# Modulated norm, gated convolution, top-k indexed attention, and output projection

A Trainium2 kernel in raw Bass, and a series of changes to it. Each change is traced through the code, then its result is given.

The kernel streams `w_ada` through four `wa` buffers to build a scale and shift, normalizes and modulates `xin` into `xT`, and multiplies it by 37 projection units taken from two `raw` buffers, each operand being split into a high and a low part. The units feed a gated convolution, an index-score selection of 256 keys and eight attention heads, after which gated outputs go through `w_out` and a final norm. SP issues the loads and stores, TensorE the matmuls into PSUM, ScalarE the copies, activations and exponentials, VectorE the sums, maxima and thresholds, and GpSimd the low parts of the weights and the convolution arithmetic. Each engine runs its own program, and explicit counting semaphores order every hand-over between engines, every buffer reuse and dependent work on one engine.

## The inputs

The reference program's inputs, by name, type and shape:

~~~text
x: float32 [1, 1024, 1024]
c: float32 [1, 1024]
positions: int32 [1, 1024]
w_ada: float32 [1024, 3072]
b_ada: float32 [3072]
norm_in: float32 [1024]
w_in: float32 [1024, 4680]
conv_w: float32 [3, 512]
conv_b: float32 [512]
gn_conv: float32 [512]
gn_attn: float32 [512]
w_out: float32 [1024, 1024]
norm_f: float32 [1024]
~~~

## The kernel

This version passes the check below. Parts that the changes do not touch are left out, as marked.

~~~python
from contextlib import ExitStack
import numpy as np
import concourse.bass as bass
from concourse import mybir
P = 128
D = 1024
S = 1024
KT = D // P
NB = S // P
HD = 64
NH = 8
NIH = 8
NT = 4
ROPE = 16
TOPK = 256
ROUND = 8
HALF = 512
EPS = 1e-6
IDX_SCALE = float(HD) ** -0.5 * float(NIH) ** -0.5
ATT_SCALE = float(HD) ** -0.5
TAKEN = -3.0e38
FUTURE = -3.3e38
BIG = 1.0e30
MAGIC = 1.5 * 2.0 ** 23
PI = 3.1415925
# ... lines 26 to 29 left out
ALU = mybir.AluOpType
ACT = mybir.ActivationFunctionType
V_C, V_NORM, V_BSH, V_BSC = 0, 8, 16, 24
V_CW, V_CB, V_GC, V_GA = 32, 44, 48, 52
V_FREQ, V_SIGN, V_EPS, V_COLS = 56, 57, 58, 64
def two_pi_parts():
    left, parts = 2 * np.pi, []
    for _ in range(3):
        m, e = np.frexp(left)
        parts.append(float(np.round(m * 256) / 256 * 2.0 ** e))
        left -= parts[-1]
    return parts + [float(left)]
UNITS = ([("ik", 0)] + [("aq", t) for t in range(NT)] + [("iq", t) for t in range(NT)]
         + [("ak", t) for t in range(NT)] + [("av", t) for t in range(NT)]
         + [(s, t) for t in range(NT) for s in ("cc", "cu", "cb", "cz")] + [("az", t) for t in range(NT)])
NU = len(UNITS)
UNIT = {u: n for n, u in enumerate(UNITS)}
STARTS = {s: 512 * i for i, s in enumerate(("cb", "cc", "cu", "cz", "aq", "ak", "av", "az", "iq"))}
NRAW = 2
# ... lines 49 to 66 left out
SCHEDULE = schedule()
EARLY = UNIT[("av", 0)]
SPLITS = {("unit", UNIT[("iq", 1)]): "aq", ("unit", UNIT[("ak", 1)]): "iq", ("unit", UNIT[("cc", 0)]): "ak"}
SCORES_IN = {UNIT[("ak", 3)]: (2, 8), UNIT[("av", 0)]: (4, 0), UNIT[("av", 1)]: (6, 0)}
HL_POOL = (2, 5)
IDX_BLOCKS = range(TOPK // P, NB)
NI = len(IDX_BLOCKS)
HALVINGS = 10
SUMS_AFTER = {2: 0, 4: 1, 6: 2, 7: 3}
NPROB = 3
Y_ORDER = [(0, 0), (1, 0), (0, 1), (1, 1)] + [(b, part) for b in range(2, NB) for part in range(2)]
Y_AT = {y: n for n, y in enumerate(Y_ORDER)}
PV_LAG = 2
OUT_TILES = {1: (3,), 2: (4,), 3: (5,), 4: (6,), 5: (7,), 6: (0, 1), 7: (2,)}
def build(nc, a):
    with ExitStack() as ctx:
        base = 16512
        used = [0]
        def at(name, shape, dt, kb):
            off = base + int(kb * 1024)
            assert off % 32 == 0
            return nc.alloc_sbuf_tensor_at(name, shape, dt, offset=off)
        def sem(name):
            return ctx.enter_context(nc.semaphore(name))
        arena = ctx.enter_context(nc.sbuf_tensor("arena", [P, 207 * 256], F32))
# ... lines 92 to 133 left out
        T = {"iq": Tiq, "aq": Taqk, "ak": Taqk}
# ... lines 135 to 145 left out
        V = at("V", [P, NB, NT, 3 * HD], F32, 113)
# ... lines 147 to 174 left out
        ps = ctx.enter_context(nc.psum_tensor("ps", [P, 8, HALF], F32))
        def two(b):
            return ps[:, b:b + 2, :].rearrange("p b n -> p (b n)")
        dx = nc.dram_tensor("rope_x", [3, NH, ROPE, S], F32).ap()
        dp = nc.dram_tensor("rope_partner", [3, NH, ROPE, S], F32).ap()
        dr = nc.dram_tensor("rope_rotated", [3, NH, ROPE, S], F32).ap()
        dqk = nc.dram_tensor("qk_halves", [2, 2, NT, P, S], F32).ap()
# ... lines 182 to 221 left out
        SECT = {"aq": 0, "iq": 1, "ak": 2}
        NBOUNCE = 6
        def score_of(i):
            o = (i * (i + 1) // 2 - 3) * P
            return score[:, o:o + (i + 1) * P]
        def bias_of(i):
            o = (i * (i + 1) // 2) * P
            return bias[:, o:o + (i + 1) * P]
        def rows(h):
            return slice(HD * (h % 2), HD * (h % 2) + HD)
        def chunks(sb):
            return [(j, max(0, j - 4 * sb)) for j in range(4 * sb + 4)]
        MAXIMA, SUMS = -1, -2
        ST = []
# ... lines 236 to 244 left out
        ST_AT = {u[:3]: n for n, u in enumerate(ST)}
        PV = [u for u in ST if u[1] >= 0]
        PV_AT = {u[:3]: n for n, u in enumerate(PV)}
        def section_low(engine, waits, sec, t):
            m = NT * SECT[sec] + t
            waits.wait_ge(s_splH, m + 1)
            engine.tensor_tensor(hlL[m % 2][:], T[sec][:, t, :], hlH[m % 2][:].bitcast(F32),
                                 ALU.subtract).then_inc(s_splL, 1)
        def low_h(engine, waits, kt, done):
            waits.wait_ge(s_h, kt + 1)
            waits.wait_ge(s_hH, kt + 1)
            engine.tensor_tensor(hL[:, kt, :], xT[:, kt, :], hH[:, kt, :].bitcast(F32), ALU.subtract).then_inc(done, 1)
        block = ctx.enter_context(nc.Block())
        @block.sync
        def _(sp):
            sp.dma_start(vec[:], a["vecs"]).then_inc(s_const, 16)
            sp.dma_start(identF[:], a["ident_f"]).then_inc(s_const, 16)
            sp.dma_start(pairs[:], a["pairs"]).then_inc(s_const, 16)
            sp.dma_start(identB[:], a["ident_b"]).then_inc(s_const, 16)
            def load(n):
                if NRAW <= n < NU + NRAW:
                    sp.wait_ge(s_wL, n - NRAW + 1)
                if n == 0:
                    sp.dma_start(raw[:, 0, :, 0:72], a["w_ik"]).then_inc(s_raw[0], 16)
                else:
                    sp.dma_start(raw[:, n % NRAW, :, :], a["w_units"][n - 1]).then_inc(s_raw[n % NRAW], 16)
            w_ada = a["w_ada"].rearrange("(k p) n -> k p n", p=P)
            for kt in range(KT):
                if kt == 4:
                    for t in range(NB):
                        sp.dma_start(xin[:, t, :], a["x"][0, P * t:P * t + P, :]).then_inc(s_x[t], 16)
                if kt >= 4:
                    sp.wait_ge(s_acc, kt - 3)
                sp.dma_start(wa[kt % 4][:], w_ada[kt, :, 0:2 * D]).then_inc(s_wa[kt % 4], 16)
                if kt in (4, 5):
                    load(kt - 4)
            load(NRAW)
            sp.wait_ge(s_hL, KT - len(HL_POOL))
            sp.wait_ge(s_hLp, len(HL_POOL))
            sp.dma_start(posi[:], a["positions"][0:1, :].broadcast_to([P, S])).then_inc(s_pos, 16)
            def rope_out(sec):
                sp.wait_ge(s_evac, UNIT[(sec, NT - 1)] + 1)
                k = SECT[sec]
                for odd in range(2):
                    b = HD * odd
                    for (lo, n, dst, to) in ((0, 16, dx, 0), (0, 8, dp, 8), (8, 8, dp, 0)):
                        sp.dma_start(dst[k, odd::2, to:to + n, :].rearrange("t r s -> r t s"),
                                     T[sec][b + lo:b + lo + n, :, :]).then_inc(s_bounce, 16)
                sp.wait_ge(s_bounce, 16 * NBOUNCE * (k + 1) + 32 * k)
                sp.wait_ge(s_back, 16 if k == 0 else 16 + 32 * k)
                sp.dma_start(cx[:], dx[k].rearrange("h r s -> (h r) s")).then_inc(s_cx, 16)
                sp.dma_start(cs[:], dp[k].rearrange("h r s -> (h r) s")).then_inc(s_cx, 16)
            def rope_back(sec):
                k = SECT[sec]
                sp.wait_ge(s_rot, k + 2)
                sp.dma_start(dr[k].rearrange("h r s -> (h r) s"), cx[:]).then_inc(s_bounce, 32)
                sp.wait_ge(s_bounce, (16 * NBOUNCE + 32) * (k + 1))
                for odd in range(2):
                    sp.dma_start(T[sec][HD * odd:HD * odd + ROPE, :, :],
                                 dr[k, odd::2, :, :].rearrange("t r s -> r t s")).then_inc(s_back, 16)
            def spill(sec):
                for t in range(NT):
                    m = NT * SECT[sec] + t
                    sp.wait_ge(s_splH, m + 1)
                    sp.wait_ge(s_splL, m + 1)
                    for half, src in enumerate((hlH[m % 2], hlL[m % 2])):
                        if sec == "iq":
                            for odd in range(2):
                                sp.dma_start(iqs[HD * half:HD * half + HD, 2 * t + odd, :].bitcast(F32),
                                             src[HD * odd:HD * odd + HD, :].bitcast(F32)).then_inc(s_spill[m % 2], 16)
                        else:
                            sp.dma_start(dqk[("aq", "ak").index(sec), half, t], src[:].bitcast(F32)).then_inc(s_spill[m % 2], 32)
            for kind, n in SCHEDULE:
                if kind != "unit":
                    continue
                if 1 <= n < NU - NRAW:
                    load(n + NRAW)
                if UNITS[n] == ("aq", 0):
                    sp.wait_ge(s_evac, 1)
                    sp.wait_ge(s_tab, 1)
                    sp.dma_start(cx[0:16, :], Tik[0:16, :]).then_inc(s_cx, 16)
                    sp.dma_start(cs[0:8, :], Tik[8:16, :]).then_inc(s_cx, 16)
                    sp.dma_start(cs[8:16, :], Tik[0:8, :]).then_inc(s_cx, 16)
                    sp.wait_ge(s_rot, 1)
                    sp.dma_start(Tik[0:16, :], cx[0:16, :]).then_inc(s_back, 16)
                if UNITS[n] == ("aq", 2):
                    sp.wait_ge(s_kiH, 1)
                    sp.dma_start(iks1[HD:P, :].bitcast(F32), iks1[0:HD, :].bitcast(F32)).then_inc(s_kidup, 16)
# ... lines 333 to 346 left out
            for h in range(NH):
                if h == 2:
                    sp.wait_ge(s_unit, NU)
                if h >= 3:
                    sp.wait_ge(s_st, PV_AT[(h - 3, 1, NB - 1)] + 1)
# ... lines 352 to 357 left out
                if h == 2:
                    for ct in range(KT):
                        sp.dma_start(wo[:, ct, :], a["w_out"][P * ct:P * ct + P, :]).then_inc(s_wo, 16)
                if h >= 4:
                    for kt in (2 * h - 8, 2 * h - 7):
# ... lines 363 to 366 left out
            sp.dma_start(bgate[:], a["b_gate"].rearrange("(o n) -> o n", o=1).broadcast_to([P, D])).then_inc(s_bg, 16)
            sp.wait_ge(s_pv, len(PV))
            sp.dma_start(normf[:], a["norm_f"].rearrange("(o n) -> o n", o=1).broadcast_to([P, D])).then_inc(s_nf, 16)
            for b in range(2):
                sp.dma_start(xe[:, b, :], a["x"][0, P * b:P * b + P, :]).then_inc(s_xe[b], 16)
            for b in range(NB):
                sp.wait_ge(s_fin, b + 1)
                sp.dma_start(a["out"][0, P * b:P * b + P, :], oe[:, b % 2, :]).then_inc(s_out[b % 2], 16)
                if b + 2 < NB:
                    sp.wait_ge(s_res, b + 1)
                    sp.dma_start(xe[:, b % 2, :], a["x"][0, P * (b + 2):P * (b + 3), :]).then_inc(s_xe[b % 2], 16)
            for i in range(2):
                sp.wait_ge(s_out[i], 16 * (NB // 2))
        @block.tensor
        def _(pe):
# ... lines 382 to 441 left out
            for kind, n in SCHEDULE:
# ... lines 443 to 449 left out
                elif kind == "vt":
                    pe.wait_ge(s_evac, UNIT[("av", n)] + 1)
                    if n == 0:
                        pe.wait_ge(s_relu, 8 * len(IDX_BLOCKS))
                    if n >= 2:
                        pe.wait_ge(s_v, n - 1)
# ... lines 456 to 484 left out
            def st_slot(u):
                if u == 0:
                    pe.wait_ge(s_cvd, NT)
                if u >= 2:
                    hh, sb, j, _ = ST[u - 2]
                    if sb == MAXIMA:
                        pe.wait_ge(s_mrow, hh + 1)
                    elif sb == SUMS:
                        pe.wait_ge(s_yln, 2 * hh + j + 1)
                    else:
                        pe.wait_ge(s_exp, PV_AT[(hh, sb, j)] + 1)
                return 4 + u % 2
            def maxima(h):
                bank = st_slot(ST_AT[(h, -1, 0)])
                pe.wait_ge(s_mp, h + 1)
                pe.transpose(ps[0:16, bank, :].bitcast(BF16)[:, 0:P], mparts[:], identB[:]).then_inc(s_mt, 1)
# ... lines 501 to 517 left out
            def values(k):
                h, sb, j, c = PV[k]
                pe.wait_ge(s_exp, k + 1)
                if j == 0 and 2 * h + sb >= 2:
                    pe.wait_ge(s_o, 2 * h + sb - 1)
                w = V[:, j, h // 2, HD * (h % 2):HD * (h % 2) + P]
                pe.matmul(ps[:, 6 + sb, P * c:HALF], w, prob[:, k % NPROB, P * c:HALF], start=(j == 0),
                          stop=(j == 4 * sb + 3), skip_group_check=True).then_inc(s_pv, 1)
            def group_sums(t):
                pe.wait_ge(s_ysq, t + 1)
                for half in range(2):
                    bank = st_slot(ST_AT[(t, SUMS, half)])
                    pe.matmul(ps[:, bank, :], pairs[:], ysq[:, HALF * half:HALF * half + HALF], start=True,
                              stop=True).then_inc(s_yss, 1)
            def gate_rows():
                pe.wait_ge(s_gacc, KT)
                pe.wait_ge(s_onesq, 1)
                pe.wait_ge(s_mx, NB * NH)
                for half in range(2):
                    mm = pe.matmul(ps[:, 2 + half, :], onesq[:], gate[:, HALF * half:HALF * half + HALF], start=True, stop=True)
                mm.then_inc(s_gp, 1)
            pe.wait_ge(s_vones, 5)
            pe.wait_ge(s_mask, len(IDX_BLOCKS))
            for x in range(NB):
                logits(0, x)
# ... lines 543 to 581 left out
            for b in range(2, NB):
                pe.wait_ge(s_og, b - 1)
                out_part(b, 0)
                out_part(b, 1)
        @block.scalar
        def _(act):
            A = nc.scalar.activation
# ... lines 589 to 597 left out
            for kt in range(KT):
                act.wait_ge(s_xtp, kt + 1)
                A(xT[:, kt, :], two(2 * (kt % 4)), ACT.Copy).then_inc(s_xt, 1)
            def split_high(n):
                act.wait_ge(s_raw[n % NRAW], 16 * (n // NRAW + 1))
                if n >= 2:
                    act.wait_ge(s_unit, n - 1)
                m = 72 if n == 0 else P
                A(wH[:, n % 2, :, 0:m], raw[:, n % NRAW, :, 0:m], ACT.Copy).then_inc(s_wH, 1)
            split_high(0)
            split_high(1)
            for kt in range(KT):
                act.wait_ge(s_h, kt + 1)
                A(hH[:, kt, :], xT[:, kt, :], ACT.Copy).then_inc(s_hH, 1)
            act.wait_ge(s_red, 1)
            A(tabS[:], ang[:], ACT.Sin).then_inc(s_trig, 1)
            A(turns[:], ang[:], ACT.Abs).then_inc(own_act, 1)
            act.wait_ge(s_red, 2)
            A(tabC[:], turns[:], ACT.Sin).then_inc(s_trig, 1)
            def evacuate(n):
                sec, t = UNITS[n]
                act.wait_ge(s_unit, n + 1)
                src = two(2 * (n % 2))
                if sec == "ik":
                    A(Tik[0:72, :], src[0:72, :], ACT.Copy).then_inc(s_evac, 1)
                elif sec in SECT:
                    if sec == "ak" and t == 0:
                        act.wait_ge(s_splL, NT)
                    A(T[sec][:, t, :], src, ACT.Copy).then_inc(s_evac, 1)
                elif sec == "av":
                    if t == 0:
                        act.wait_ge(s_idx, NIH * len(IDX_BLOCKS))
                    if t >= 2:
                        act.wait_ge(s_vt, t - 1)
                    A(vst[:, t % 2, :], src, ACT.Copy).then_inc(s_evac, 1)
                elif sec == "cc":
                    if t >= 1:
                        act.wait_ge(s_cvs, t)
                    A(convc[:], src, ACT.Copy).then_inc(s_evac, 1)
                elif sec == "cu":
                    A(convu[:], src, ACT.Copy).then_inc(s_evac, 1)
                elif sec == "cb":
                    if t == 0:
                        act.wait_ge(s_splL, 3 * NT)
                    else:
                        act.wait_ge(s_cvn, t)
                    A(convb[:], src, ACT.Copy).then_inc(s_evac, 1)
                elif sec == "cz":
                    if t == 0:
                        act.wait_ge(s_spill[0], 16 * 24)
                        act.wait_ge(s_spill[1], 16 * 24)
                    A(yconv[:, t, :], src, ACT.Silu).then_inc(s_evac, 1)
                elif sec == "az":
                    A(azs[:, t, :], src, ACT.Silu).then_inc(s_evac, 1)
            def taps(t):
                act.wait_ge(s_cvs, t + 1)
                A(conv0[:], convs[:, 2:2 + S], ACT.Identity, bias=vec[:, V_CB + t:V_CB + t + 1],
                  scale=vec[:, V_CW + 8 + t:V_CW + 9 + t]).then_inc(s_cvt, 1)
                A(conv1[:], convs[:, 1:1 + S], ACT.Copy, scale=vec[:, V_CW + 4 + t:V_CW + 5 + t]).then_inc(s_cvt, 1)
                act.wait_ge(s_cvy, 2 * t + 1)
                A(conv1[:], convs[:, 0:S], ACT.Copy, scale=vec[:, V_CW + t:V_CW + 1 + t]).then_inc(s_cvt, 1)
            for kind, n in SCHEDULE:
                if kind == "unit":
                    evacuate(n)
                    if n + 2 < NU and n != EARLY:
                        split_high(n + 2)
                    sec, t = UNITS[n]
                    if sec == "cb":
                        taps(t)
                    if sec == "cz":
                        act.wait_ge(s_cvy, 2 * t + 2)
                        A(conv0[:], convb[:], ACT.Square).then_inc(s_cvq, 1)
                    if UNITS[n] == ("aq", 1):
                        act.wait_ge(s_back, 16)
# ... lines 672 to 692 left out
                    A(conv1[:], conv1[:], ACT.Exp, scale=-0.5).then_inc(s_cvr, 1)
                if (kind, n) in SPLITS:
                    sec = SPLITS[(kind, n)]
                    for t in range(NT):
                        m = NT * SECT[sec] + t
                        if t == 0:
                            act.wait_ge(s_back, 16 + 32 * (SECT[sec] + 1))
                        if m >= 2:
                            act.wait_ge(s_spill[m % 2], 64 * (m // 2))
                        A(hlH[m % 2][:], T[sec][:, t, :], ACT.Copy).then_inc(s_splH, 1)
            def exps(h):
                for sb in range(2):
                    if sb == 1 and h in OUT_TILES:
                        act.wait_ge(s_wo, 16 * KT)
                        for ct in OUT_TILES[h]:
                            A(hH[:, ct, :], wo[:, ct, :], ACT.Copy).then_inc(s_woH, 1)
                    for j, c in chunks(sb):
                        k = PV_AT[(h, sb, j)]
                        act.wait_ge(s_st, k + 1)
                        if k == 0:
                            act.wait_ge(s_vt, NT)
                        if k >= NPROB:
                            act.wait_ge(s_pv, k - NPROB + 1)
                        A(prob[:, k % NPROB, P * c:HALF], ps[:, 4 + ST_AT[(h, sb, j)] % 2, P * c:HALF], ACT.Exp,
                          scale=ATT_SCALE).then_inc(s_exp, 1)
            def pair_rstd(t):
                for half in range(2):
                    act.wait_ge(s_yss, 2 * t + half + 1)
                    z = ysq[:, HALF * half:HALF * half + HALF]
                    A(z, ps[:, 4 + ST_AT[(t, SUMS, half)] % 2, :], ACT.Ln, scale=1.0 / HD,
                      bias=vec[:, V_EPS:V_EPS + 1]).then_inc(s_yln, 1)
                for half in range(2):
                    z = ysq[:, HALF * half:HALF * half + HALF]
                    act.wait_ge(s_yln, 2 * t + half + 1)
                    A(z, z, ACT.Exp, scale=-0.5).then_inc(s_yrs, 1)
            def high(b, part):
                if b >= 2:
                    act.wait_ge(s_op, b - 1)
                if part:
                    act.wait_ge(s_ya, NT)
                A(yH[b % 2][:, NT * part:NT * part + NT, :], (yconv, ya)[part][:, :, P * b:P * b + P], ACT.Copy).then_inc(s_yH, 1)
# ... lines 734 to 743 left out
            for b in range(NB):
                if b + 2 < NB:
                    high(b + 2, 0)
                    high(b + 2, 1)
                act.wait_ge(s_res, b + 1)
                if b >= 2:
                    act.wait_ge(s_out[b % 2], 16 * (b // 2))
                A(oe[:, b % 2, :], te[:, b % 2, :], ACT.Square, accum_out=fin[:, b:b + 1]).then_inc(s_fsq, 1)
                act.wait_ge(s_fv, b + 1)
                A(finr[:, b:b + 1], fin[:, b:b + 1], ACT.Sqrt).then_inc(s_fs, 1)
        @block.vector
        def _(dve):
            v = nc.vector
            chain = [0]
            def link(ins):
                chain[0] += 1
                ins.then_inc(own_dve, 1)
                dve.wait_ge(own_dve, chain[0])
            v.memset(onesF[:], 1.0).then_inc(s_ones, 1)
            for r in range(ROUND):
                v.memset(ramp[:, r:r + 1], float(r)).then_inc(s_ones, 1)
            dve.wait_ge(s_csilu, 1)
            def ada_sum(kt):
                dve.wait_ge(s_wa[kt % 4], 16 * (kt // 4 + 1))
                if kt == 0:
                    v.tensor_scalar(acc[:], wa[0][:], csilu[:, 0:1], None, ALU.mult).then_inc(s_acc, 1)
                else:
                    dve.wait_ge(s_acc, kt)
                    v.scalar_tensor_tensor(acc[:], wa[kt % 4][:], csilu[:, kt:kt + 1], acc[:], ALU.mult, ALU.add).then_inc(s_acc, 1)
            for kt in range(4):
                ada_sum(kt)
            dve.wait_ge(s_sumsq, NB)
            v.tensor_scalar(sumsq, sumsq, 1.0 / D, EPS, ALU.mult, ALU.add).then_inc(s_var, 1)
            dve.wait_ge(s_std, 1)
            link(v.reciprocal(rstd, rstd))
            for t in range(NB):
                v.tensor_scalar(xin[:, t, :], xin[:, t, :], rstd[:, t:t + 1], None, ALU.mult).then_inc(s_xn, 1)
            for kt in range(4, KT):
                ada_sum(kt)
            dve.wait_ge(s_modp, 1)
            v.tensor_tensor(shift, ps[:, 0, 0:KT], vec[:, V_BSH:V_BSH + KT], ALU.add)
            link(v.tensor_tensor(amp, ps[:, 0, KT:2 * KT], vec[:, V_BSC:V_BSC + KT], ALU.add))
            link(v.scalar_tensor_tensor(amp, amp, 1.0, vec[:, V_NORM:V_NORM + KT], ALU.add, ALU.mult))
            for kt in range(KT + 1):
                if kt < KT:
                    dve.wait_ge(s_xt, kt + 1)
                    v.tensor_scalar(xT[:, kt, :], xT[:, kt, :], amp[:, kt:kt + 1], shift[:, kt:kt + 1], ALU.mult, ALU.add).then_inc(s_h, 1)
                if kt >= 1 and kt - 1 not in HL_POOL:
                    low_h(v, dve, kt - 1, s_hL)
            dve.wait_ge(s_pos, 16)
# ... lines 794 to 797 left out
            for part in two_pi_parts():
                link(v.scalar_tensor_tensor(ang[:], turns[:], -part, ang[:], ALU.mult, ALU.add))
            v.tensor_scalar(ang[:], ang[:], PI, -PI, ALU.min, ALU.max).then_inc(s_red, 1)
            dve.wait_ge(own_act, 1)
            v.tensor_scalar(turns[:], turns[:], -1.0, float(np.pi / 2), ALU.mult, ALU.add).then_inc(s_red, 1)
            dve.wait_ge(s_trig, 2)
            v.tensor_scalar(tabS[:], tabS[:], vec[:, V_SIGN:V_SIGN + 1], None, ALU.mult).then_inc(s_tab, 1)
            dve.wait_ge(s_tab, 1)
            def rotate(k, n, count):
                dve.wait_ge(s_cx, count)
                v.tensor_tensor(cx[0:n, :], cx[0:n, :], tabC[0:n, :], ALU.mult)
                link(v.tensor_tensor(cs[0:n, :], cs[0:n, :], tabS[0:n, :], ALU.mult))
                v.tensor_tensor(cx[0:n, :], cx[0:n, :], cs[0:n, :], ALU.add).then_inc(s_rot, 1)
            rotate(0, ROPE, 48)
            dve.wait_ge(s_iwt, 1)
# ... lines 813 to 829 left out
            for i in IDX_BLOCKS:
                n = (i + 1) * P
                for h in range(NIH):
# ... lines 833 to 836 left out
                    else:
                        dve.wait_ge(s_score, u)
                        v.scalar_tensor_tensor(score_of(i), relu[:, u % 2, 0:n], wsgn[:, i, h:h + 1], score_of(i),
                                               ALU.mult, ALU.add).then_inc(s_score, 1)
                b = i - IDX_BLOCKS[0]
                dve.wait_ge(s_score, NIH * (b + 1))
                v.tensor_reduce(lo[:, b:b + 1], score_of(i), mybir.AxisListType.X, ALU.min).then_inc(s_range, 1)
                v.tensor_reduce(step[:, b:b + 1], score_of(i), mybir.AxisListType.X, ALU.max).then_inc(s_range, 1)
            def find_threshold():
# ... lines 846 to 850 left out
                with dve.Fori(0, HALVINGS):
                    v.tensor_tensor(cand, lo, step, ALU.add).then_inc(s_halve, 1)
                    dve.wait_ge(s_halve, 1)
                    for b, i in enumerate(IDX_BLOCKS):
# ... lines 855 to 861 left out
                    v.tensor_tensor(count, good, step, ALU.mult).then_inc(s_halve, 1)
                    v.scalar_tensor_tensor(good, good, -TAKEN, cand, ALU.mult, ALU.add).then_inc(s_halve, 1)
                    dve.wait_ge(s_halve, NI + 4)
                    v.tensor_tensor(lo, lo, count, ALU.add).then_inc(s_halve, 1)
                    v.tensor_tensor(hi, hi, good, ALU.min).then_inc(s_halve, 1)
                    v.tensor_scalar(step, step, 0.5, None, ALU.mult).then_inc(s_halve, 1)
                    dve.wait_ge(s_halve, NI + 7)
                    dve.sem_clear(s_halve)
            def take_above():
                for b, i in enumerate(IDX_BLOCKS):
# ... lines 872 to 876 left out
                    dve.wait_ge(s_count, 2 * b + 1)
                    v.scalar_tensor_tensor(score_of(i), above[:, 0:n], TAKEN, score_of(i), ALU.mult, ALU.add).then_inc(s_count, 1)
                dve.wait_ge(s_count, 2 * NI)
                v.tensor_scalar(need, count, -1.0, float(TOPK), ALU.mult, ALU.add).then_inc(s_need, 1)
                dve.wait_ge(s_most, 1)
                link(v.tensor_scalar(most, most, 1.0 / ROUND, 0.5 - 0.5 / ROUND, ALU.mult, ALU.add))
# ... lines 883 to 906 left out
            for i in IDX_BLOCKS:
                top_keys(i)
            dve.wait_ge(s_mask, len(IDX_BLOCKS))
            dve.wait_ge(s_vones, 5)
            def row_max(h, x):
                i = NB - 1 - x
                u = NB * h + x
                dve.wait_ge(s_lg, u + 1)
                if u == NB * h:
                    if h >= 1:
                        dve.wait_ge(s_mp, h)
                src = two(2 * (u % 2))[:, 0:(i + 1) * P]
                v.tensor_tensor_reduce(src, src, bias_of(i), 1.0, -3.0e38, ALU.add, ALU.max, mx[:, i:i + 1]).then_inc(s_mx, 1)
            def max_parts(h):
                dve.wait_ge(s_mx, NB * (h + 1))
                if h >= 1:
                    dve.wait_ge(s_mt, h)
                link(v.tensor_scalar(mparts[:, 0:NB], mx[:], -1.0, None, ALU.mult))
                v.scalar_tensor_tensor(mparts[:, NB:2 * NB], mx[:], -1.0, mparts[:, 0:NB], ALU.mult, ALU.subtract).then_inc(s_mp, 1)
            def max_rows(h):
                dve.wait_ge(s_mt, h + 1)
                if h == 0:
                    dve.wait_ge(s_delta, 16)
                if h >= 2:
                    dve.wait_ge(s_st, PV_AT[(h - 2, 1, NB - 1)] + 1)
                src = ps[0:16, 4 + ST_AT[(h, -1, 0)] % 2, :].bitcast(BF16)[:, 0:P]
                v.tensor_tensor(mrow[h % 2][:], src.rearrange("p (o n) -> p o n", o=1).broadcast_to([16, NB, P]), delta[:],
                                ALU.mult).then_inc(s_mrow, 1)
            def head_out(h, sb):
                dve.wait_ge(s_pv, PV_AT[(h, sb, 4 * sb + 3)] + 1)
                r, d = rows(h), rows(h + 1)
                if 2 * h + sb:
                    dve.wait_ge(s_o, 2 * h + sb)
                link(v.reciprocal(rden[r, :], ps[d, 6 + sb, :]))
                v.tensor_tensor(ya[r, h // 2, HALF * sb:HALF * sb + HALF], ps[r, 6 + sb, :], rden[r, :], ALU.mult).then_inc(s_o, 1)
            def gate_sum(kt):
                dve.wait_ge(s_gw[kt % 2], 16 * (kt // 2 + 1))
                if kt == 0:
                    v.tensor_scalar(gate[:], gw[:, 0, :], csilu[:, 0:1], None, ALU.mult).then_inc(s_gacc, 1)
                else:
                    dve.wait_ge(s_gacc, kt)
                    v.scalar_tensor_tensor(gate[:], gw[:, kt % 2, :], csilu[:, kt:kt + 1], gate[:], ALU.mult, ALU.add).then_inc(s_gacc, 1)
            def pair_gate(t):
                dve.wait_ge(s_yn, t + 1)
                v.scalar_tensor_tensor(ya[:, t, :], ya[:, t, :], vec[:, V_GA + t:V_GA + t + 1], azs[:, t, :],
                                       ALU.mult, ALU.mult).then_inc(s_ya, 1)
            def low_y(b, part):
                dve.wait_ge(s_yH, Y_AT[(b, part)] + 1)
                k = slice(NT * part, NT * part + NT)
                v.tensor_tensor(yL[b % 2][:, k, :], (yconv, ya)[part][:, :, P * b:P * b + P],
                                yH[b % 2][:, k, :].bitcast(F32), ALU.subtract).then_inc(s_yL, 1)
            for x in range(NB):
                row_max(0, x)
            max_parts(0)
            max_rows(0)
            for h in range(NH):
                more = h + 1 < NH
                for x in range(NB - 1):
                    if x == 4 and h:
                        head_out(h - 1, 1)
                    if more:
                        row_max(h + 1, x)
                head_out(h, 0)
                if more:
                    row_max(h + 1, NB - 1)
                    max_parts(h + 1)
                    max_rows(h + 1)
                if 2 <= h <= 5:
                    gate_sum(2 * h - 4)
                    gate_sum(2 * h - 3)
                if h in (3, 5, 7):
# ... lines 978 to 981 left out
            dve.wait_ge(s_bg, 16)
            v.tensor_tensor(gate[:], two(2), bgate[:], ALU.add).then_inc(s_gate, 1)
            head_out(NH - 1, 1)
            pair_gate(NT - 1)
            low_y(0, 1)
            low_y(1, 1)
            dve.wait_ge(s_gate, 1)
            dve.wait_ge(s_nf, 16)
            for b in range(NB):
                dve.wait_ge(s_op, b + 1)
                if b >= 2:
                    dve.wait_ge(s_fin, b - 1)
                v.tensor_tensor(te[:, b % 2, :], two(2 * (b % 2)), gate[:], ALU.mult).then_inc(s_og, 1)
                dve.wait_ge(s_og, b + 1)
                dve.wait_ge(s_xe[b % 2], 16 * (b // 2 + 1))
                v.tensor_tensor(te[:, b % 2, :], te[:, b % 2, :], xe[:, b % 2, :], ALU.add).then_inc(s_res, 1)
                if b + 2 < NB:
                    low_y(b + 2, 0)
                    low_y(b + 2, 1)
                dve.wait_ge(s_fsq, b + 1)
                v.tensor_scalar(fin[:, b:b + 1], fin[:, b:b + 1], 1.0 / D, EPS, ALU.mult, ALU.add).then_inc(s_fv, 1)
                dve.wait_ge(s_fs, b + 1)
                link(v.reciprocal(finr[:, b:b + 1], finr[:, b:b + 1]))
                if b >= 2:
                    dve.wait_ge(s_out[b % 2], 16 * (b // 2))
                v.scalar_tensor_tensor(oe[:, b % 2, :], te[:, b % 2, :], finr[:, b:b + 1], normf[:], ALU.mult, ALU.mult).then_inc(s_fin, 1)
        @block.gpsimd
        def _(pool):
            g = nc.gpsimd
            g.memset(onesB[:], 1.0).then_inc(s_vones, 1)
            def split_low(n):
                m = 72 if n == 0 else P
                pool.wait_ge(s_wH, n + 1)
                g.tensor_tensor(wL[:, n % 2, :, 0:m], raw[:, n % NRAW, :, 0:m], wH[:, n % 2, :, 0:m].bitcast(F32),
                                ALU.subtract).then_inc(s_wL, 1)
# ... lines 1017 to 1020 left out
            for kind, n in SCHEDULE:
                if kind == "unit":
# ... lines 1023 to 1025 left out
                    if sec == "cb":
                        pool.wait_ge(s_evac, UNIT[("cu", t)] + 1)
                        if t == 0:
                            pool.wait_ge(s_splL, 3 * NT)
                            g.memset(convs[:, 0:2], 0.0).then_inc(s_pad, 1)
                        g.tensor_tensor(convs[:, 2:2 + S], convc[:], convu[:], ALU.mult).then_inc(s_cvs, 1)
                        split_low(n + 2)
                        pool.wait_ge(s_cvt, 3 * t + 2)
                        g.tensor_tensor(conv0[:], conv0[:], conv1[:], ALU.add).then_inc(s_cvy, 1)
                        pool.wait_ge(s_cvt, 3 * t + 3)
                        pool.wait_ge(s_cvy, 2 * t + 1)
                        g.tensor_tensor(conv0[:], conv0[:], conv1[:], ALU.add).then_inc(own_pool, 1)
                        pool.wait_ge(own_pool, 3 * t + 1)
                        pool.wait_ge(s_evac, n + 1)
                        g.tensor_tensor(convb[:], convb[:], conv0[:], ALU.mult).then_inc(s_cvy, 1)
                elif kind == "idx":
                    pool.wait_ge(s_score, NIH * (n - 1))
                    pool.wait_ge(s_range, 2 * (n - 1))
                    d = score_of(n)[:, P * n:P * n + P]
                    g.affine_select(out=d, in_=d, compare_op=ALU.is_ge, fill=FUTURE, base=0, pattern=[[-1, P]],
# ... lines 1046 to 1048 left out
                elif kind == "cn":
                    pool.wait_ge(s_cvr, n + 1)
                    pool.wait_ge(s_cvy, 2 * n + 2)
                    g.tensor_tensor(convb[:], convb[:], conv1[:], ALU.mult).then_inc(own_pool, 1)
                    pool.wait_ge(own_pool, 3 * n + 2)
                    g.tensor_scalar(convb[:], convb[:], vec[:, V_GC + n:V_GC + n + 1], None, ALU.mult).then_inc(own_pool, 1)
                    pool.wait_ge(own_pool, 3 * n + 3)
                    pool.wait_ge(s_evac, UNIT[("cz", n)] + 1)
                    g.tensor_tensor(yconv[:, n, :], yconv[:, n, :], convb[:], ALU.mult).then_inc(s_cvn, 1)
                if (kind, n) == ("unit", 5):
                    g.memset(bias[:, 0:3 * P], 0.0).then_inc(s_vones, 1)
                    pool.wait_ge(s_vones, 2)
                    for i in range(2):
                        d = bias_of(i)[:, P * i:P * i + P]
                        g.affine_select(out=d, in_=d, compare_op=ALU.is_ge, fill=-BIG, base=0, pattern=[[-1, P]],
                                        channel_multiplier=1).then_inc(s_vones, 1)
                if (kind, n) == ("unit", UNIT[("cb", 1)]):
                    pool.wait_ge(s_need, 1)
                    g.partition_all_reduce(most, need, P, bass.bass_isa.ReduceOp.max).then_inc(s_most, 1)
                if (kind, n) == ("unit", UNIT[("av", 0)]):
                    pool.wait_ge(s_idx, NIH * len(IDX_BLOCKS))
                    g.memset(V[:, :, :, HD:2 * HD], 1.0).then_inc(s_vones, 1)
                if SPLITS.get((kind, n)) == "ak":
                    for t in range(NT):
                        section_low(g, pool, SPLITS[(kind, n)], t)
            def pair_square(t):
                pool.wait_ge(s_o, 4 * (t + 1))
                if t == 0:
                    g.memset(onesq[:], 1.0).then_inc(s_onesq, 1)
                else:
                    pool.wait_ge(s_yn, t)
                g.tensor_tensor(ysq[:], ya[:, t, :], ya[:, t, :], ALU.mult).then_inc(s_ysq, 1)
            def pair_scale(t):
                pool.wait_ge(s_yrs, 2 * t + 2)
                g.tensor_tensor(ya[:, t, :], ya[:, t, :], ysq[:], ALU.mult).then_inc(s_yn, 1)
            def out_low(h):
                for ct in OUT_TILES[h]:
                    done = sum(len(OUT_TILES[x]) for x in range(1, h)) + OUT_TILES[h].index(ct)
                    pool.wait_ge(s_woH, done + 1)
                    g.tensor_tensor(hL[:, ct, :], wo[:, ct, :], hH[:, ct, :].bitcast(F32),
                                    ALU.subtract).then_inc(s_woL, 1)
            out_low(1)
            for t in range(NT):
                pair_square(t)
                if t < NT - 1:
                    out_low(2 * t + 2)
                pair_scale(t)
                if t < NT - 1:
                    out_low(2 * t + 3)
INPUTS = ("x", "positions", "w_ada", "w_out", "norm_f", "b_gate", "w_ik", "w_units", "vecs", "ident_f", "ident_b",
          "pairs", "delta")
def kernel(x, c, positions, w_ada, b_ada, norm_in, w_in, conv_w, conv_b, gn_conv, gn_attn, w_out, norm_f):
    import ml_dtypes
    import concourse.bacc as bacc
    from concourse.bass_utils import run_bass_kernel_spmd
    def columns(v):
        return np.asarray(v).reshape(-1, P).T
    w_in = np.asarray(w_in)
    tiles = np.stack([w_in[:, STARTS[s] + P * t:STARTS[s] + P * t + P] for s, t in UNITS[1:]])
    freq = np.float32(500000.0) ** (-np.arange(ROPE // 2, dtype=np.float32) / np.float32(ROPE // 2))
    row = np.arange(P) % ROPE
    vecs = np.zeros((P, V_COLS), np.float32)
    for at, v in ((V_C, c), (V_NORM, norm_in), (V_BSH, b_ada[:D]), (V_BSC, b_ada[D:2 * D]), (V_CW, conv_w),
                  (V_CB, conv_b), (V_GC, gn_conv), (V_GA, gn_attn)):
        v = columns(v)
        vecs[:, at:at + v.shape[1]] = v
    vecs[:, V_FREQ] = freq[row % (ROPE // 2)]
    vecs[:, V_SIGN] = np.where(row < ROPE // 2, -1.0, 1.0)
    vecs[:, V_EPS] = EPS
    group = np.arange(P) // HD
    arrays = {
        "x": x, "positions": positions, "w_ada": w_ada, "w_out": w_out, "norm_f": norm_f, "b_gate": b_ada[2 * D:],
        "w_ik": w_in[:, 4608:4680].reshape(KT, P, 72).transpose(1, 0, 2),
        "w_units": tiles.reshape(NU - 1, KT, P, P).transpose(0, 2, 1, 3),
        "vecs": vecs, "ident_f": np.eye(P, dtype=np.float32), "ident_b": np.eye(P).astype(ml_dtypes.bfloat16),
        "pairs": (group[:, None] == group[None, :]).astype(np.float32),
        "delta": (np.arange(16)[:, None, None] % NB == np.arange(NB)[None, :, None]).repeat(P, 2).astype(ml_dtypes.bfloat16),
    }
    arrays = {"in_" + k: np.ascontiguousarray(arrays[k]) for k in INPUTS}
    nc = bacc.Bacc("TRN2", target_bir_lowering=False, num_devices=1)
    aps = {k: nc.dram_tensor("in_" + k, arrays["in_" + k].shape, mybir.dt.from_np(arrays["in_" + k].dtype),
                             kind="ExternalInput").ap() for k in INPUTS}
    aps["out"] = nc.dram_tensor("out", (1, S, D), F32, kind="ExternalOutput").ap()
    build(nc, aps)
    return run_bass_kernel_spmd(nc, [arrays], core_ids=[0]).results[0]["out"]
~~~

## The check

Each version is built for the chip and then run in the instruction-level simulator with its race detector on. The run must end, and the outputs must be finite and agree with the reference within bounds. A version can fail by a data race (a PSUM bank conflict among them), a semaphore race, a deadlock, NaN or inf, wrong values, a read of memory that it has not written, or a refusal by the build. The simulator fills memory that was never written with NaN and refuses most reads of bytes that still belong to an earlier tile.

## Change 1, to the kernel above

~~~diff
--- before.py
+++ after.py
@@ -702,11 +702,11 @@
                         A(hlH[m % 2][:], T[sec][:, t, :], ACT.Copy).then_inc(s_splH, 1)
             def exps(h):
                 for sb in range(2):
-                    if sb == 1 and h in OUT_TILES:
-                        act.wait_ge(s_wo, 16 * KT)
-                        for ct in OUT_TILES[h]:
+                    for j, c in chunks(sb):
+                        if sb == 0 and j in (1, 3) and j // 2 < len(OUT_TILES.get(h, ())):
+                            act.wait_ge(s_wo, 16 * KT)
+                            ct = OUT_TILES[h][j // 2]
                             A(hH[:, ct, :], wo[:, ct, :], ACT.Copy).then_inc(s_woH, 1)
-                    for j, c in chunks(sb):
                         k = PV_AT[(h, sb, j)]
                         act.wait_ge(s_st, k + 1)
                         if k == 0:
~~~

The change moves the `wo` to `hH` copies in `exps` from the start of the `sb == 1` pass to chunks 1 and 3 of the `sb == 0` pass. Two things are to be checked: whether `s_wo` can reach `16 * KT` without any `s_exp` that `exps(1)` posts after its first chunk, and whether the copies keep the tile order that `out_low` counts on `s_woH`.

On SP the eight `wo` loads stand in the step `h == 2` and post 8 × 16 = 128 on `s_wo`. The printed wait of that loop in front of them is `sp.wait_ge(s_unit, NU)`; the wait on `s_st` begins only with `h >= 3`. `NU` is 37, and ScalarE's schedule loop, which precedes `exps`, holds `evacuate(36)` with its own wait for `s_unit` at 37. ScalarE therefore enters `exps(1)` with `s_unit` complete. Stopping at `j == 1`, after one `s_exp` of that head, withholds nothing the `wo` loads need, and the units that used `hH` are over.

`chunks(0)` gives `j` from 0 to 3, so `j // 2` is 0 at chunk 1 and 1 at chunk 3. Head 0 has no tile, head 6 has two, and the other heads have one. The copies run 3, 4, 5, 6, 7, 0, 1, 2 and raise `s_woH` from 1 to 8. `out_low(6)` waits for 6 and 7 with tiles 0 and 1, and `out_low(7)` for 8 with tile 2, so each count stands for the tile its reader takes.

Verdict: it passes the check.

Result: the version passed the check.

## Change 2, to the kernel above

~~~diff
--- before.py
+++ after.py
@@ -270,7 +270,7 @@
                     sp.dma_start(raw[:, n % NRAW, :, :], a["w_units"][n - 1]).then_inc(s_raw[n % NRAW], 16)
             w_ada = a["w_ada"].rearrange("(k p) n -> k p n", p=P)
             for kt in range(KT):
-                if kt == 4:
+                if kt == 3:
                     for t in range(NB):
                         sp.dma_start(xin[:, t, :], a["x"][0, P * t:P * t + P, :]).then_inc(s_x[t], 16)
                 if kt >= 4:
~~~

The change issues the eight `xin` loads before the load of `wa[3]` instead of after it. Two things are to be checked: whether nothing else still uses the bytes of `xin` when its loads go out at `kt == 3`, and whether the `wa[3]` load, now behind them, still meets the `s_wa[3]` wait in `ada_sum(3)` with no wait in a circle.

SP has no wait before `kt == 4`. The constants and `wa[0]` to `wa[2]` go out freely, and at the old place the `xin` loads also stood ahead of the first `sp.wait_ge(s_acc, kt - 3)`. The move thus gives up no wait on any engine. It turns round one issue order only, that of the eight `xin` loads and the first `wa[3]` load. The Trainium skill's "DMA: Bandwidth & Descriptors" states that one queue does not order the completion of its transfers, so that order protected nothing. The two tensors are also live together: `ada_sum(3)` reads `wa[3]` before VectorE scales `xin`. Their bytes are separate, and the `xin` loads meet no user that they did not already meet at the old place.

The `wa[3]` load follows eight loads that wait for nothing, and `if kt >= 4` exempts it from `s_acc`. It posts 16 on `s_wa[3]`, which is what `ada_sum(3)` waits for. Its reload at `kt == 7` needs `s_acc` at 4, which that same call posts after reading. SP's waits at `kt` 4 to 7 ask for 1 to 4, and the first loop, `range(4)`, posts all four, so no circle forms.

Verdict: it passes the check.

Result: the version passed the check.

## Change 3, on top of change 2

This one passes the check and is taken as given; some later changes start from it.

~~~diff
--- before.py
+++ after.py
@@ -276,9 +276,10 @@
                 if kt >= 4:
                     sp.wait_ge(s_acc, kt - 3)
                 sp.dma_start(wa[kt % 4][:], w_ada[kt, :, 0:2 * D]).then_inc(s_wa[kt % 4], 16)
-                if kt in (4, 5):
-                    load(kt - 4)
-            load(NRAW)
+                if kt in (3, 4):
+                    load(kt - 3)
+            for n in range(2, NRAW):
+                load(n)
             sp.wait_ge(s_hL, KT - len(HL_POOL))
             sp.wait_ge(s_hLp, len(HL_POOL))
             sp.dma_start(posi[:], a["positions"][0:1, :].broadcast_to([P, S])).then_inc(s_pos, 16)
@@ -317,7 +318,7 @@
             for kind, n in SCHEDULE:
                 if kind != "unit":
                     continue
-                if 1 <= n < NU - NRAW:
+                if n + NRAW < NU:
                     load(n + NRAW)
                 if UNITS[n] == ("aq", 0):
                     sp.wait_ge(s_evac, 1)
@@ -770,7 +771,7 @@
                 else:
                     dve.wait_ge(s_acc, kt)
                     v.scalar_tensor_tensor(acc[:], wa[kt % 4][:], csilu[:, kt:kt + 1], acc[:], ALU.mult, ALU.add).then_inc(s_acc, 1)
-            for kt in range(4):
+            for kt in range(3):
                 ada_sum(kt)
             dve.wait_ge(s_sumsq, NB)
             v.tensor_scalar(sumsq, sumsq, 1.0 / D, EPS, ALU.mult, ALU.add).then_inc(s_var, 1)
@@ -778,7 +779,7 @@
             link(v.reciprocal(rstd, rstd))
             for t in range(NB):
                 v.tensor_scalar(xin[:, t, :], xin[:, t, :], rstd[:, t:t + 1], None, ALU.mult).then_inc(s_xn, 1)
-            for kt in range(4, KT):
+            for kt in range(3, KT):
                 ada_sum(kt)
             dve.wait_ge(s_modp, 1)
             v.tensor_tensor(shift, ps[:, 0, 0:KT], vec[:, V_BSH:V_BSH + KT], ALU.add)
@@ -962,7 +963,7 @@
             for h in range(NH):
                 more = h + 1 < NH
                 for x in range(NB - 1):
-                    if x == 4 and h:
+                    if x == 2 and h:
                         head_out(h - 1, 1)
                     if more:
                         row_max(h + 1, x)
@@ -992,9 +993,6 @@
                 if b >= 2:
                     dve.wait_ge(s_fin, b - 1)
                 v.tensor_tensor(te[:, b % 2, :], two(2 * (b % 2)), gate[:], ALU.mult).then_inc(s_og, 1)
-                dve.wait_ge(s_og, b + 1)
-                dve.wait_ge(s_xe[b % 2], 16 * (b // 2 + 1))
-                v.tensor_tensor(te[:, b % 2, :], te[:, b % 2, :], xe[:, b % 2, :], ALU.add).then_inc(s_res, 1)
                 if b + 2 < NB:
                     low_y(b + 2, 0)
                     low_y(b + 2, 1)
@@ -1095,6 +1093,10 @@
                 pair_scale(t)
                 if t < NT - 1:
                     out_low(2 * t + 3)
+            for b in range(NB):
+                pool.wait_ge(s_og, b + 1)
+                pool.wait_ge(s_xe[b % 2], 16 * (b // 2 + 1))
+                g.tensor_tensor(te[:, b % 2, :], te[:, b % 2, :], xe[:, b % 2, :], ALU.add).then_inc(s_res, 1)
 INPUTS = ("x", "positions", "w_ada", "w_out", "norm_f", "b_gate", "w_ik", "w_units", "vecs", "ident_f", "ident_b",
           "pairs", "delta")
 def kernel(x, c, positions, w_ada, b_ada, norm_in, w_in, conv_w, conv_b, gn_conv, gn_attn, w_out, norm_f):
~~~

## Change 4, to the kernel above

~~~diff
--- before.py
+++ after.py
@@ -276,9 +276,10 @@
                 if kt >= 4:
                     sp.wait_ge(s_acc, kt - 3)
                 sp.dma_start(wa[kt % 4][:], w_ada[kt, :, 0:2 * D]).then_inc(s_wa[kt % 4], 16)
-                if kt in (4, 5):
-                    load(kt - 4)
-            load(NRAW)
+                if kt in (3, 4):
+                    load(kt - 3)
+            for n in range(2, NRAW):
+                load(n)
             sp.wait_ge(s_hL, KT - len(HL_POOL))
             sp.wait_ge(s_hLp, len(HL_POOL))
             sp.dma_start(posi[:], a["positions"][0:1, :].broadcast_to([P, S])).then_inc(s_pos, 16)
~~~

The change issues `load(0)` and `load(1)` one step earlier and replaces `load(NRAW)` with a loop over `range(2, NRAW)`. Two things are to be checked: whether every unit from 2 on is still loaded once, so that `split_high` finds its count on `s_raw`, and whether the bytes of `raw` are free when `load(0)` goes out at `kt == 3`.

`NRAW` is 2, so `for n in range(2, NRAW)` has no trips. The schedule loop keeps `if 1 <= n < NU - NRAW`, which issues `load(3)` to `load(36)`. `load(0)` and `load(1)` go out among the `wa` loads, and `load(2)` is issued nowhere.

Even units fill `raw[:, 0]`. `load(0)` brings `s_raw[0]` to 16, and the next load that posts there is `load(4)`, at schedule entry 2. `split_high(2)` on ScalarE waits for `s_raw[0]` at 16 × (2 // 2 + 1) = 32, which only `load(4)` could supply. `load(4)` on SP waits for `s_wL` at 4 - 2 + 1 = 3. `split_low(0)` and `split_low(1)` give 2, and the third post comes from `split_low(2)` on GpSimd, which waits for `s_wH` at 3. That count is posted by `split_high(2)`. ScalarE waits for SP, SP for GpSimd, and GpSimd for ScalarE.

At `kt == 3`, `load(0)` carries no wait. The printed users of `raw` are `load`, `split_high` and `split_low`, and both splits wait on counts that start with this load. The earlier issue does not break here; the circle over unit 2 stops the run.

Verdict: it deadlocks.

Result: the version deadlocked.

~~~text
DeadlockException: Deadlock detected!
simulate(): machine quiescent with 16 timeline(s) still parked — deadlock:
  core 0 I-177: parked on SemWait { wait: SyncWait { sync_type: semaphore, id: 134, ant_name: Some("s_wL"), wait_mode: sem_ge_imm, wait_value: Some(3), wait_reg: None }, receive_overhead_ns: 0 }
  core 0 I-4420: parked on SemWait { wait: SyncWait { sync_type: semaphore, id: 131, ant_name: Some("s_raw0"), wait_mode: sem_ge_imm, wait_value: Some(32), wait_reg: None }, receive_overhead_ns: 4 }
  core 0 I-5365: parked on SemWait { wait: SyncWait { sync_type: semaphore, id: 143, ant_name: Some("s_kiH"), wait_mode: sem_ge_imm, wait_value: Some(1), wait_reg: None }, receive_overhead_ns: 7 }
[cut]
~~~

## Change 5, on top of change 3

~~~diff
--- before.py
+++ after.py
@@ -270,7 +270,7 @@
                     sp.dma_start(raw[:, n % NRAW, :, :], a["w_units"][n - 1]).then_inc(s_raw[n % NRAW], 16)
             w_ada = a["w_ada"].rearrange("(k p) n -> k p n", p=P)
             for kt in range(KT):
-                if kt == 3:
+                if kt == 4:
                     for t in range(NB):
                         sp.dma_start(xin[:, t, :], a["x"][0, P * t:P * t + P, :]).then_inc(s_x[t], 16)
                 if kt >= 4:
~~~

The change moves the eight `xin` loads back behind the load of `wa[3]` and `load(0)`, to the start of step `kt == 4`. Two things are to be checked: whether the `xin` loads are issued ahead of any `s_acc` wait that depends on `s_sumsq`, and whether the `wa` reloads still follow their readers with `ada_sum(3)` placed after the `xin` scaling.

At `kt == 4` the block with the eight `xin` loads stands above `if kt >= 4: sp.wait_ge(s_acc, kt - 3)`. It therefore goes out before the first `s_acc` wait on SP, behind only loads that wait for nothing, the last of them `wa[3]` and `load(0)`. The waits at `kt` 4, 5 and 6 ask for 1, 2 and 3, which `ada_sum(0)` to `ada_sum(2)` post ahead of `dve.wait_ge(s_sumsq, NB)`. Only the wait at `kt == 7` asks for 4, a count that `ada_sum(3)` posts behind the `s_sumsq` wait. The `xin` loads that wait rests on were issued three steps earlier, so no circle closes.

The two loops, `range(3)` and `range(3, KT)`, call `ada_sum` once for each of 0 to 7, and every call after the first waits for `s_acc` at its own `kt`. Counts 1, 2, 3 and 4 thus mean that `wa[0]`, `wa[1]`, `wa[2]` and `wa[3]` have been read. The reloads at `kt` 4 to 7 wait for exactly these. When `ada_sum(3)` waits for `s_wa[3]` at 16, the reload cannot have been issued, and `ada_sum(7)` waits for 32.

Verdict: it passes the check.

Result: the version passed the check.

## Change 6, on top of change 1

~~~diff
--- before.py
+++ after.py
@@ -270,14 +270,14 @@
                     sp.dma_start(raw[:, n % NRAW, :, :], a["w_units"][n - 1]).then_inc(s_raw[n % NRAW], 16)
             w_ada = a["w_ada"].rearrange("(k p) n -> k p n", p=P)
             for kt in range(KT):
-                if kt == 4:
+                if kt == 3:
                     for t in range(NB):
                         sp.dma_start(xin[:, t, :], a["x"][0, P * t:P * t + P, :]).then_inc(s_x[t], 16)
                 if kt >= 4:
                     sp.wait_ge(s_acc, kt - 3)
                 sp.dma_start(wa[kt % 4][:], w_ada[kt, :, 0:2 * D]).then_inc(s_wa[kt % 4], 16)
-                if kt in (4, 5):
-                    load(kt - 4)
+                if kt in (3, 4):
+                    load(kt - 3)
             load(NRAW)
             sp.wait_ge(s_hL, KT - len(HL_POOL))
             sp.wait_ge(s_hLp, len(HL_POOL))
@@ -609,11 +609,6 @@
             for kt in range(KT):
                 act.wait_ge(s_h, kt + 1)
                 A(hH[:, kt, :], xT[:, kt, :], ACT.Copy).then_inc(s_hH, 1)
-            act.wait_ge(s_red, 1)
-            A(tabS[:], ang[:], ACT.Sin).then_inc(s_trig, 1)
-            A(turns[:], ang[:], ACT.Abs).then_inc(own_act, 1)
-            act.wait_ge(s_red, 2)
-            A(tabC[:], turns[:], ACT.Sin).then_inc(s_trig, 1)
             def evacuate(n):
                 sec, t = UNITS[n]
                 act.wait_ge(s_unit, n + 1)
@@ -656,7 +651,14 @@
                 A(conv1[:], convs[:, 1:1 + S], ACT.Copy, scale=vec[:, V_CW + 4 + t:V_CW + 5 + t]).then_inc(s_cvt, 1)
                 act.wait_ge(s_cvy, 2 * t + 1)
                 A(conv1[:], convs[:, 0:S], ACT.Copy, scale=vec[:, V_CW + t:V_CW + 1 + t]).then_inc(s_cvt, 1)
-            for kind, n in SCHEDULE:
+            evacuate(0)
+            split_high(2)
+            act.wait_ge(s_red, 1)
+            A(tabS[:], ang[:], ACT.Sin).then_inc(s_trig, 1)
+            A(turns[:], ang[:], ACT.Abs).then_inc(own_act, 1)
+            act.wait_ge(s_red, 2)
+            A(tabC[:], turns[:], ACT.Sin).then_inc(s_trig, 1)
+            for kind, n in SCHEDULE[1:]:
                 if kind == "unit":
                     evacuate(n)
                     if n + 2 < NU and n != EARLY:
@@ -778,7 +780,7 @@
             link(v.reciprocal(rstd, rstd))
             for t in range(NB):
                 v.tensor_scalar(xin[:, t, :], xin[:, t, :], rstd[:, t:t + 1], None, ALU.mult).then_inc(s_xn, 1)
-            for kt in range(4, KT):
+            for kt in range(3, KT):
                 ada_sum(kt)
             dve.wait_ge(s_modp, 1)
             v.tensor_tensor(shift, ps[:, 0, 0:KT], vec[:, V_BSH:V_BSH + KT], ALU.add)
~~~

The change issues the `xin` and first `raw` loads one step earlier, moves the Sin and Abs work after `evacuate(0)` and `split_high(2)`, and starts the second `ada_sum` loop at 3. Two things are to be checked: whether the two `ada_sum` loops add each `kt` into `acc` exactly once, and whether `s_acc` still protects `wa[3]` from its reload at `kt == 7`.

The first loop is still `for kt in range(4)`, and the second is now `for kt in range(3, KT)`. `ada_sum` runs for 0 to 3, then for 3 to 7, which is nine calls for eight `kt`. `ada_sum(3)` adds to `acc` twice. That is a wrong sum, but values are compared only when the run is over, and the next place is met earlier.

SP reloads `wa[3]` at `kt == 7` behind `sp.wait_ge(s_acc, kt - 3)`, which asks for 4. The first `ada_sum(3)` posts the fourth `s_acc`, so after the first loop SP is free to issue that reload, raising `s_wa[3]` from 16 to 32. VectorE meanwhile goes through the `s_sumsq` and `s_std` waits and the `xin` scaling, then makes the second `ada_sum(3)`. It waits for `s_wa[3]` at 16 × (3 // 4 + 1) = 16, which the first load has already met, and for `s_acc` at 3, which is also past.

Neither wait covers the reload. The second read of `wa[3]` and the DMA writing block 7 into it are unordered, so the read may find either block: a data race that harms a chip as well.

Verdict: it fails with a data race.

Result: the version failed with a data race.

~~~text
RaceCondition: Single-core race (core 0)
READ(wa3_77) without proper synchronization with prior op WRITE(wa3_77) that updates s_wa3 to 32, but this READ only waited on s_wa3 >= 16. The prior op is SDMA packets on HWDGE queue of SP (qSPDynamicHW) engines 0,1,2,3,4,5,6,7,8,9,10,11,12,13,14,15 (#21 on engine 0).
Prior Instruction I-163 :  SP DMACopy wait:S[s_acc]>=4 out=[dt.float32@wa3_77_set:[[2048, 128], [1, 2048]]] in=[dt.float32@in_w_ada_set+2752512:[[3072, 128], [1, 2048]]] queue=qSPDynamicHW mode=Copy oob_is_err=True cce_op=AluOpType.bypass single_packet=False ant_dge_precooked=True  update:S[s_wa3]+=16
[cut]
~~~

## Change 7, on top of change 3

~~~diff
--- before.py
+++ after.py
@@ -276,10 +276,9 @@
                 if kt >= 4:
                     sp.wait_ge(s_acc, kt - 3)
                 sp.dma_start(wa[kt % 4][:], w_ada[kt, :, 0:2 * D]).then_inc(s_wa[kt % 4], 16)
-                if kt in (3, 4):
-                    load(kt - 3)
-            for n in range(2, NRAW):
-                load(n)
+                if kt in (4, 5):
+                    load(kt - 4)
+            load(NRAW)
             sp.wait_ge(s_hL, KT - len(HL_POOL))
             sp.wait_ge(s_hLp, len(HL_POOL))
             sp.dma_start(posi[:], a["positions"][0:1, :].broadcast_to([P, S])).then_inc(s_pos, 16)
~~~

The change returns `load(0)` and `load(1)` to steps 4 and 5 and puts `load(NRAW)` back ahead of the `posi` load. Two things are to be checked: whether `load(2)` is issued exactly once, given the schedule loop's condition `n + NRAW < NU`, and whether each `s_raw` count that `split_high` waits for stands for its own unit's data in `raw`.

`load(NRAW)` stands ahead of the `posi` load and is `load(2)`. The schedule loop keeps `if n + NRAW < NU`, with `NU` 37, so its entry `n` = 0 also calls `load(2)`. Unit 2 is loaded twice into `raw[:, 0]`. Both calls carry the same wait, `s_wL` at 2 - 2 + 1 = 1. That follows from `split_low(0)`, then `split_high(0)`, and so from `s_raw[0]` at 16, which is `load(0)`. Between the two calls SP waits for `s_hL` at 6 and `s_hLp` at 2, and neither follows from `s_raw[0]` at 32.

The second copy can therefore write the same bytes while the first is in flight. The Trainium skill's "DMA: Bandwidth & Descriptors" states that one queue does not order two DMAs and that only the completion semaphore does. This is a write-write race on `raw`.

For the counts, `load(0)` and the two copies give `s_raw[0]` 48. `split_high(4)` waits for 16 × (4 // 2 + 1) = 48, so that count no longer stands for unit 4. The two copies carry equal data, but this second fault would harm a chip; it lies at a later schedule entry, and the race comes first.

Verdict: it fails with a data race.

Result: the version failed with a data race.

~~~text
RaceCondition: Single-core race (core 0)
WRITE(raw_52) without proper synchronization with prior op WRITE(raw_52) that updates s_raw0 to 32, but this WRITE only waited on s_raw0 >= 16. Both are SDMA packets (numbered per (queue, engine) ring, over the whole run, in the order their producers registered them): prior is packets on HWDGE queue of SP (qSPDynamicHW) engines 0,1,2,3,4,5,6,7,8,9,10,11,12,13,14,15 (#22 on engine 0); current is packets on HWDGE queue of SP (qSPDynamicHW) engines 0,1,2,3,4,5,6,7,8,9,10,11,12,13,14,15 (#24 on engine 0): same ring (engine 0), but no packet from #22 up to (not including) #24 carries DMB or WB, and [cut]
[cut]
~~~
